# A change to a kernel

A Trainium2 kernel in Tile. Each change is traced through the code before it is run; then its result is given, and at the end why.

## The inputs

From the reference program:

~~~python
D_MODEL = 1024
BATCH = 1
SEQ = 2048
DEPTH = 2
CONV_WIDTH = D_MODEL // 2
CONV_HEADS = 8
CONV_K = 3
POOL_WIDTH = D_MODEL // 2
POOL_WINDOWS = (2, 4, 8, 16)
POOL_GROUPS = len(POOL_WINDOWS)
POOL_GROUP_DIM = POOL_WIDTH // POOL_GROUPS
MIX_WIDTH = CONV_WIDTH + POOL_WIDTH
IN_COLS = 4 * CONV_WIDTH + 2 * POOL_WIDTH
NORM_EPS = 1e-6
kernel_name = "hybrid_shortconv_pool_parallel_adaln"
_drawn_inputs = setup_inputs
def setup_inputs(seed: int = 0) -> dict:
    key = jax.random.key(seed)
    ks = jax.random.split(key, 12)
    f32 = jnp.float32
    x = jax.random.normal(ks[0], (BATCH, SEQ, D_MODEL), f32)
    c = jax.random.normal(ks[1], (BATCH, D_MODEL), f32)
    w_ada = jax.random.normal(ks[2], (DEPTH, D_MODEL, 3 * D_MODEL), f32) * D_MODEL ** -0.5
    b_ada = 0.01 * jax.random.normal(ks[3], (DEPTH, 3 * D_MODEL), f32)
    g_pre = 1.0 + 0.02 * jax.random.normal(ks[4], (DEPTH, D_MODEL), f32)
    w_in = jax.random.normal(ks[5], (DEPTH, D_MODEL, IN_COLS), f32) * D_MODEL ** -0.5
    w_conv = jax.random.normal(ks[6], (DEPTH, CONV_K, CONV_WIDTH), f32) * CONV_K ** -0.5
    w_pool = jax.random.normal(ks[7], (DEPTH, POOL_GROUPS, POOL_GROUP_DIM, POOL_GROUP_DIM), f32) * POOL_GROUP_DIM ** -0.5
    pool_scale = 1.0 + 0.1 * jax.random.normal(ks[8], (DEPTH, POOL_WIDTH), f32)
    w_out = jax.random.normal(ks[9], (DEPTH, MIX_WIDTH, D_MODEL), f32) * MIX_WIDTH ** -0.5
    g_post = 1.0 + 0.02 * jax.random.normal(ks[10], (DEPTH, D_MODEL), f32)
    return {"x": x, "c": c, "w_ada": w_ada, "b_ada": b_ada, "g_pre": g_pre, "w_in": w_in,
            "w_conv": w_conv, "w_pool": w_pool, "pool_scale": pool_scale,
            "w_out": w_out, "g_post": g_post}
def setup_inputs(seed=0):
    import zlib
    import numpy as np
    out = dict(_drawn_inputs(seed))
    spreads = {}
    factors = {'b_ada': 2.823, 'g_post': 3.656}
    for name, (base, spread) in spreads.items():
        noise = np.random.default_rng([zlib.crc32(name.encode()), seed]).standard_normal(out[name].shape)
        drawn = base * np.exp(spread * noise) if base else spread * noise
        out[name] = __import__('jax').numpy.asarray(drawn.astype(out[name].dtype))
    for name, factor in factors.items():
        out[name] = (out[name] * factor).astype(out[name].dtype)
    return out
~~~

## The kernel

This version passes the check below. Parts that the changes do not touch are left out, as marked.

~~~python
from contextlib import ExitStack, contextmanager
import concourse.bass as bass
import concourse.tile as tile
from concourse import mybir
from concourse._compat import with_exitstack
F32 = mybir.dt.float32
F32R = mybir.dt.float32r
AF = mybir.ActivationFunctionType
ALU = mybir.AluOpType
P = 128
D = 1024
T = 2048
DEPTH = 2
KT = D // P
KH = KT // 2
HS = 512
# ... lines 17 to 19 left out
NCG = 4
# ... lines 21 to 26 left out
EXTRA = (2, 6)
@with_exitstack
def trunk(ctx: ExitStack, tc: tile.TileContext, xt, c, wada, vec, rcp, win, wupt, wpool, wout, out):
    nc = tc.nc
    const = ctx.enter_context(tc.tile_pool(name="const", bufs=1))
    slots = ctx.enter_context(tc.tile_pool(name="slots", bufs=1))
    held = {}
    @contextmanager
    def working(t, r, n, w, v):
        with ExitStack() as st:
            for name, bufs in (("t", t), ("r", r), ("l", n), ("w", w), ("v", v)):
                if bufs:
                    held[name] = st.enter_context(tc.tile_pool(name=name + str(t), bufs=bufs, reuse_waits="tile"))
# ... lines 40 to 42 left out
    psa = ctx.enter_context(tc.tile_pool(name="psa", bufs=2, space=bass.MemoryType.PSUM))
    def tmp(name, dtype=F32):
        return held["t"].tile([P, HALO + TB], dtype, tag="t", name=name)
    def half(name, dtype=F32):
        return held["r"].tile([P, HS], dtype, tag="r", name=name)
    def landing(name, dtype=F32):
        return held["l"].tile([P, HS], dtype, tag="l", name=name)
    def slot(i, shape, name, dtype=F32R):
        return slots.tile(shape, dtype, tag=f"q{i}", name=name)
# ... lines 52 to 54 left out
        return psa.tile([P, HS], F32, tag="aux", name=name)
# ... lines 56 to 69 left out
        nc.gpsimd.memset(hz[l], 0.0)
        nc.gpsimd.memset(hu[l], 0.0)
    wu = {
        (l, g): dram.tile([P, KT, P], F32, name=f"wu{l}_{g}") for l in range(DEPTH) for g in range(NCG)
    }
    x1 = [dram.tile([P, KT, TB], F32, name=f"x1_{b}") for b in range(NB)]
    yin = {(l, b): dram.tile([P, KT, TB], F32, name=f"yin{l}_{b}") for l in range(DEPTH) for b in range(NB)}
    late = [dram.tile([P, KH, 3, HS], F32, name=f"late{n}") for n in range(DEPTH * NB)]
    sums = {
        (l, n): dram.tile([P, 2, 4, KH * P], F32R, name=f"sums{l}_{n}") for l in range(DEPTH) for n in range(3 * NCG)
    }
    ysp = {
        (l, b): dram.tile([P, KT, TB], F32, name=f"ysp{l}_{b}") for l in range(DEPTH) for b in range(NB)
    }
    epsc = const.tile([P, 1], F32, name="epsc")
    nc.vector.memset(epsc, EPS)
    E2, E1 = 0.7, 1.22
    class Work:
        def __init__(self):
            self.q = []
        def run(self, us):
            while us > 0 and self.q:
                try:
                    c = next(self.q[0])
                except StopIteration:
                    self.q.pop(0)
                    continue
                if c is None:
                    break
                us -= c
            return us
        def drain(self):
# ... lines 102 to 140 stand in the diff
            nc.scalar.copy(hi, src)
        else:
            e_hi.tensor_copy(hi, src)
        e_lo.tensor_tensor(lo, src, hi.bitcast(F32), op=ALU.subtract)
    class Weights:
        def __init__(self, src, places, raw=None):
            self.src, self.places, self.raws, self.ws = src, places, {}, {}
            self.raw = raw or (lambda: held["w"].tile([P, HS], F32, tag="w", name="raw"))
            self.loaded = self.highs = self.settled = 0
        def load(self, upto):
            while self.loaded < min(upto, len(self.src)):
                m = self.loaded
                self.raws[m] = self.raw()
                nc.sync.dma_start(self.raws[m].rearrange("p (a b) -> p a b", b=P), self.src[m])
                self.loaded += 1
        def high(self, upto):
            self.load(upto)
            while self.highs < min(upto, len(self.src)):
                m = self.highs
                self.ws[m] = slot(self.places[m % len(self.places)], [P, 2, KH, P], "ws")
                nc.scalar.copy(self.ws[m][:, 0], self.raws[m].rearrange("p (a b) -> p a b", b=P))
                self.highs += 1
        def settle(self, upto):
            us = 0
            self.high(upto)
            while self.settled < min(upto, len(self.src)):
                m = self.settled
                t, raw = self.ws[m], self.raws.pop(m).rearrange("p (a b) -> p a b", b=P)
                nc.vector.tensor_tensor(t[:, 1], raw, t[:, 0].bitcast(F32), op=ALU.subtract)
                self.settled += 1
                us += E2
            return us
    def load_first(src, dst, raw, defer):
        raw = raw.rearrange("p (a b) -> p a b", b=P)
        nc.sync.dma_start(raw, src)
        parts = [
            lambda n=n: split(raw[:, n * KH : (n + 1) * KH], dst[n][:, 0], dst[n][:, 1], nc.scalar, nc.gpsimd)
# ... lines 178 to 180 left out
        defer.append(parts[1])
# ... lines 182 to 197 left out
    def ada_task(l, j):
        w = []
        def load():
            for n in range(2):
                w.append(landing("adaw"))
# ... lines 203 to 219 left out
    def rsqrt_steps(ps, n, r):
        v = half("rs_v")[:, :n]
        a = half("rs_a")[:, :n]
        nc.scalar.activation(a, ps, AF.Ln, bias=epsc)
        nc.scalar.activation(v, ps, AF.Identity, bias=epsc)
# ... lines 225 to 228 left out
    def rsqrt_short(ps, n, r, between=None):
        for i, _ in enumerate(rsqrt_steps(ps, n, r)):
            if i == 0 and between is not None:
                between()
        return r
    def mean_split(acc):
        ah, al = half("ah", F32R), half("al", F32R)
        split(acc, ah, al, nc.scalar, nc.vector)
        return ah, al
    def mean_mm(parts):
        ps = aux("ps_stat")
        for i in range(2):
            nc.tensor.matmul(ps, lhsT=ones, rhs=parts[i], start=i == 0, stop=i == 1)
        return ps
    def add_square(accs, s, src):
        if s not in accs:
            accs[s] = half("acc")
            nc.scalar.activation(accs[s], src, AF.Square)
            return 0
        q = half("sq")
        nc.scalar.activation(q, src, AF.Square)
        nc.vector.tensor_tensor(accs[s], accs[s], q, op=ALU.add)
        return E2
    def x_src(l, k, o, n):
        if l == 0:
            return xt[k * P : (k + 1) * P, o : o + n]
        return x1[o // TB][:, k, o % TB : o % TB + n]
    def x_pair(l, q, o, n):
        if l == 0:
            return xt[2 * q * P : 2 * (q + 1) * P, o : o + n].rearrange("(k p) t -> p k t", p=P)
        return x1[o // TB][:, 2 * q : 2 * q + 2, o % TB : o % TB + n]
    def out_dst(k, o, n, m=1):
        return out[k * P : (k + m) * P, o : o + n]
    xstat = {}
    ry = {}
    def x_stat_task(b, s, k, accs, later):
        t = []
        def load():
            t.append(landing("xin"))
            nc.sync.dma_start(t[0], x_src(0, k, b * TB + s * HS, HS))
# ... lines 269 to 275 stand in the diff
            if not first:
                nc.vector.tensor_tensor(accs[s], accs[s], q, op=ALU.add)
                yield E2
            if k == KT - 1:
                yield from stat_steps(accs.pop(s), (0, b, s), later)
        return load, steps, E2 * ((k > 0) + (k == KT - 1))
    def stat_steps(acc, key, later):
        ah, al = half("ah", F32R), half("al", F32R)
# ... lines 284 to 291 stand in the diff
    def prenorm_lo(hi, lo, l, k, u):
        nc.vector.scalar_tensor_tensor(lo, u, mod[:, l, k : k + 1], hi.bitcast(F32), op0=ALU.add, op1=ALU.subtract)
    PASSES = ((0, 0), (0, 1), (1, 0))
    def mm_k(ws, ps, rhs, k, first, last, passes=PASSES, end=(1, 0)):
        for wi, ri in passes:
            for s in range(len(ps)):
                nc.tensor.matmul(
                    ps[s],
                    lhsT=ws[k // KH][:, wi, k % KH, :],
                    rhs=rhs(k, ri, s),
                    start=first and (wi, ri) == PASSES[0],
                    stop=last and (wi, ri) == end,
                )
    wp = {}
    def load_wpool(l):
        wp[l] = const.tile([P, NCG, P], F32, tag="wp", name="wp")
        nc.sync.dma_start(wp[l], wpool[l])
    def mix_task(l, g, n, later):
        raw = []
        def load():
            raw.append(landing("wupt"))
            nc.sync.dma_start(raw[0].rearrange("p (a b) -> p a b", b=P), wupt[l, g][:, n * KH : (n + 1) * KH])
        def steps():
            ps = aux("ps_wu")
# ... lines 316 to 327 stand in the diff
    PAIR_OF = {"A": ("ua", "ca"), "P": ("up", "gp"), "B": ("ba", "ga")}
# ... lines 329 to 342 stand in the diff
        def steps():
            r0, r1 = [t.bitcast(F32) for t in rs]
            x, xh = pair(half("s13", F32R)), pair(half("s13h", F32R))
            xf = x.bitcast(F32)
            tt = nc.vector.tensor_tensor
            a21, a11, a22, a12 = r0[:, 0], r0[:, 1], r1[:, 0], r1[:, 1]
            tt(xf[:, 0], a21, a22, op=ALU.add)
            tt(xf[:, 1], a11, a21, op=ALU.subtract)
            tt(r0[:, 1], xf[:, 0], a11, op=ALU.subtract)
            tt(r1[:, 1], a12, r0[:, 1], op=ALU.subtract)
            yield 4 * 0.4
            yield None
            nc.scalar.copy(xh, xf)
            for t in rs:
                nc.scalar.copy(t[:, 0], t.bitcast(F32)[:, 1])
            yield None
            tt(x, xf, xh.bitcast(F32), op=ALU.subtract)
            for t in rs:
                tt(t[:, 1], t.bitcast(F32)[:, 1], t.bitcast(F32)[:, 0], op=ALU.subtract)
            dst = sums[l, n]
            nc.gpsimd.dma_start(dst[:, 0, 0:4:2, cols].bitcast(F32), xh.bitcast(F32))
            nc.gpsimd.dma_start(dst[:, 1, 0:4:2, cols].bitcast(F32), xf)
            for m in range(2):
                nc.gpsimd.dma_start(dst[:, :, 1 + 2 * m, cols].bitcast(F32), rs[m].bitcast(F32))
            yield E2 + 0.8
        return load, steps, E2 + 2.4
    START_ORDER = [("ua", 0), ("ua", 1)] + [(kind, i) for i in range(2) for kind in ("ca", "ba", "ga")]
    START_ORDER += [(kind, i) for i in range(2) for kind in ("up", "gp")]
    START_ORDER += [(kind, i) for i in range(2, NCG) for kind in ("ua", "up", "ca", "gp", "ba", "ga")]
    IN_ORDER = [(kind, i) for i in range(NCG) for kind in ("ua", "up", "ca", "gp", "ba", "ga")]
    def windows(l, b, g, u):
        nc.vector.tensor_copy(hu[l][:, g, :], u[:, TB : TB + HALO])
        cur, w = u, 1
        while w < WINDOWS[g]:
            nxt = tmp("win")
# ... lines 378 to 382 left out
        if b == 0:
            e = half("edge")[:, :HALO]
# ... lines 385 to 400 left out
    class Later:
        def __init__(self):
            self.now, self.q = 0, []
        def __call__(self, n, f):
            self.q.append((self.now + n, f))
# ... lines 406 to 411 left out
        def flush(self):
            while self.q:
                self.tick()
    def in_phase(l, b, hrhs, tasks, later, started, yplaces, wplaces):
# ... lines 416 to 418 left out
        def put_y(k, t, o, n):
            for h in halves(o, n):
                d = y[k][h // HS] = slot(yplaces[k][h // HS], [P, 2, HS], "y")
                nc.scalar.copy(d[:, 0], t[:, h - o : h - o + HS])
# ... lines 423 to 427 left out
        def use_up(g, o, n, pss):
            u = tmp("u")
            nc.vector.tensor_copy(u[:, :HALO], hu[l][:, g, :])
            for h, ps in zip(halves(o, n), pss):
                nc.scalar.copy(u[:, HALO + h : HALO + h + HS], ps)
            yield 0.2
            us[g] = yield from windows(l, b, g, u)
        def use_gp(g, o, n, pss):
            m = us[g]
            sg = tmp("sgp")[:, :TB]
# ... lines 438 to 443 left out
        def use_ua(i, o, n, pss):
            if o == 0:
                usb[i] = tmp("ua")
            for h, ps in zip(halves(o, n), pss):
                nc.scalar.copy(usb[i][:, h : h + HS], ps)
            yield None
        def use_ca(i, o, n, pss):
            if o == 0:
                zt[i] = tmp("z")
                ct[i] = tmp("cv")
# ... lines 454 to 466 left out
        def use_ga(i, o, n, pss):
            t = ct[i][:, o : o + n]
            sg = tmp("sga")[:, :n]
# ... lines 470 to 476 left out
        order = START_ORDER
        pss, wss, other_half = started
        first = len(wss)
        work = Work()
        mixes = [mix_task(l, 0, n, later) for n in range(2)]
        for load, _, _ in mixes:
            load()
        ws = Weights([w_src(l, *order[n], h) for n in range(first, len(order)) for h in range(2)], wplaces)
        uses = [use[order[n][0]](order[n][1], 0, HS, [pss[n]]) for n in range(first)]
        for _ in range(5):
            next(other_half)
        next(uses[0])
        next(uses[1])
        next(uses[2])
        for _ in other_half:
            pass
        for steps in uses:
            for _ in steps:
                pass
        for part in (range(0, 3), range(3, first)):
            ps1 = {n: bank("ps_in") for n in part} if part[0] == 0 else {}
            for n, k in [(n, k) for k in range(KT) for n in part] if ps1 else [(n, k) for n in part for k in range(KT)]:
                if n not in ps1:
                    ps1[n] = bank("ps_in")
                    work.run(5)
                if n == 4 and k == 0:
                    for _, steps, _ in mixes:
                        for _ in steps():
                            pass
                mm_k(wss[n], [ps1[n]], lambda k, ri, s_: hrhs(k, ri, 1), k, k == 0, k == KT - 1)
                if part[0]:
                    later.tick()
                    work.run(0.6)
                if k == KT - 1:
                    kind, i = order[n]
                    work.q.append(use[kind](i, HS, HS, [ps1[n]]))
                if n == 4 and k == KT - 1:
                    ws.load(2)
                if n == 5 and k == KT - 1:
                    ws.high(1)
                    ws.load(3)
                if n == 6:
                    if k == 3:
                        ws.settle(1)
# ... lines 521 to 527 stand in the diff
            m = 2 * (n - first)
            for k in range(KT):
                mm_k([ws.ws[m], ws.ws[m + 1]], ps, hrhs, k, k == 0, k == KT - 1)
                later.tick()
                free = 1.25
                hh = m + k // KH
                if k % KH == 0:
                    ws.high(hh + 3)
                    ws.load(hh + 5)
                if k % KH == 1:
                    free -= ws.settle(hh + 3)
                free = work.run(free)
                if free > 0:
                    bg.run(free + 1)
            work.q.append(use[kind](i, 0, TB, ps))
        work.drain()
        bg.drain()
        later.flush()
        return lambda k: y[k]
    PRODUCTS = (
        ("A11", "B11"), ("S2", "T2"), ("S3", "T3"), ("S1", "T1"), ("A12", "B21"), ("A22", "T4"), ("S4", "B22"),
    )
    EARLY = ("B11", "T2", "T3", "T1")
# ... lines 551 to 557 stand in the diff
        ct = {}
        nm = 7 * len(PAIRS)
        pos = {"load": 0, "high": 0, "settle": 0}
        def load(upto):
            while pos["load"] < min(upto, nm):
                m = pos["load"]
                n, (a, _) = m // 7, PRODUCTS[m % 7]
                kind, i = PAIRS[n]
                if a in SUM:
                    ops[m] = slot(ring[m % len(ring)], [P, 2, KH, P], "ws")
                    nc.gpsimd.dma_start(ops[m].rearrange("p a b c -> p a (b c)"), sums[l, n][:, :, SUM[a]])
                else:
                    row, part = QUARTER[a]
                    raws[m] = held["w"].tile([P, HS], F32, tag="w", name="raw")
                    nc.sync.dma_start(
                        raws[m].rearrange("p (a b) -> p a b", b=P), w_src(l, PAIR_OF[kind][row], i, part)
                    )
                pos["load"] += 1
        def high(upto):
            load(upto)
            while pos["high"] < min(upto, nm):
                m = pos["high"]
                if m in raws:
                    ops[m] = slot(ring[m % len(ring)], [P, 2, KH, P], "ws")
                    nc.scalar.copy(ops[m][:, 0], raws[m].rearrange("p (a b) -> p a b", b=P))
                pos["high"] += 1
        def settle(upto):
            us = 0
            high(upto)
            while pos["settle"] < min(upto, nm):
                m = pos["settle"]
                if m in raws:
                    raw = raws.pop(m).rearrange("p (a b) -> p a b", b=P)
                    nc.vector.tensor_tensor(ops[m][:, 1], raw, ops[m][:, 0].bitcast(F32), op=ALU.subtract)
# ... lines 592 to 595 left out
            if k == NCG - 1:
                kept[k] = t
            else:
                nc.gpsimd.dma_start(yin[l, b][:, k], t)
        lo = slice(0, HS)
        hi = slice(HS, TB)
        mult, add = ALU.mult, ALU.add
        tt = nc.vector.tensor_tensor
        def after_a(i, z, second, v, d):
            tt(second[:, hi], v, second[:, hi], op=mult)
            nc.vector.tensor_copy(hz[l][:, i, :], z[:, TB : TB + 2])
            ct[i] = tmp("cv")[:, :TB]
            yield E2 + 0.1
            yield from conv(l, i, ct[i], z, 0, TB)
        def after_b(i, t, second, v):
            tt(t[:, hi], v, t[:, hi], op=mult)
            yield E2
            tt(t, t, second, op=mult)
            put_y(i, t)
            yield E1
        def after_p(i, u, second):
            pd = yield from windows(l, b, i, u)
            pool_gate(l, i, pd, second)
            put_y(NCG + i, pd)
            yield E1
        mix = Work()
        load(LOAD)
        high(HIGH)
        settle(SETTLE)
        for f in fills[:4]:
            f[0]()
        for f in fills[:4]:
# ... lines 628 to 634 stand in the diff
                z = tmp("z")
                nc.vector.tensor_copy(z[:, :2], hz[l][:, i, :])
                second = z[:, 2 : 2 + TB]
            else:
                second = tmp("second")[:, :TB]
            if kind == "P":
                u = tmp("u")
                nc.vector.tensor_copy(u[:, :HALO], hu[l][:, i, :])
            a = c = d = v = None
            for p, (_, hn) in enumerate(PRODUCTS):
                m = 7 * n + p
                load(m + 1 + LOAD)
                ps = bank("ps_in") if p < 4 else (a, c, d)[p - 4]
                for k in range(KH):
                    for wi, ri in PASSES:
                        nc.tensor.matmul(
                            ps, lhsT=ops[m][:, wi, k, :], rhs=h[hn][k][:, ri, :],
                            start=p < 4 and k == 0 and (wi, ri) == (0, 0), stop=k == KH - 1 and (wi, ri) == (1, 0),
                            skip_group_check=p > 3,
                        )
                later.tick()
                free = 2.5
                if n == 0:
                    if p in (0, 1):
                        for f in fills[4 + 4 * p : 8 + 4 * p]:
                            f[1]()
                            free -= E2
                        for f in fills[8 + 4 * p : 12 + 4 * p]:
# ... lines 663 to 669 stand in the diff
                high(m + 1 + HIGH)
                if p == 0:
                    a = ps
                    v = held["v"].tile([P, HS], F32, tag="v", name="v")
                    nc.scalar.copy(v, a)
                elif p == 1:
                    tt(v, ps, v, op=add)
                    free -= E2
                elif p == 2:
                    c = ps
                    tt(second[:, hi], c, v, op=add)
                    free -= E2
                elif p == 3:
                    d = ps
                    tt(second[:, hi], d, second[:, hi], op=add)
                    free -= E2
                elif p == 4 and kind == "P":
                    nc.scalar.copy(u[:, HALO : HALO + HS], a)
                elif p == 5:
                    tt(second[:, lo], c, v, op=add)
                    free -= E2
                    if kind == "A":
                        tt(second[:, lo], a, second[:, lo], op=mult)
                        free -= E2
                    else:
                        nc.scalar.activation(second, second, AF.Silu)
                    if kind == "B":
                        mix.drain()
                        t = ct[i]
                        tt(t[:, lo], a, t[:, lo], op=mult)
                        free -= E2
                elif p == 6:
                    if kind == "P":
                        tt(u[:, HALO + HS :], d, v, op=add)
                        mix.q.append(after_p(i, u, second))
                    else:
                        tt(v, d, v, op=add)
                        mix.q.append(after_a(i, z, second, v, d) if kind == "A" else after_b(i, t, second, v))
                    free -= E2
                free = mix.run(free)
                if (n or p > 3) and n < len(PAIRS) - 1:
                    bg.run(max(free, 0.1))
                if n == len(PAIRS) - 2 and p == 6:
                    bg.drain()
        mix.drain()
        later.flush()
# ... lines 716 to 719 left out
    def y_fills(l, b, yplaces):
        y = [[None] * NH for _ in range(KT)]
        raws = {}
        def load(k, s):
            raws[k, s] = landing("yraw")
            nc.sync.dma_start(raws[k, s], yin[l, b][:, k, s * HS : (s + 1) * HS])
        def settle(k, s, kept):
            t = y[k][s] = slot(yplaces[k][s], [P, 2, HS], "y")
            src = kept[k][:, s * HS : (s + 1) * HS] if k in kept else raws.pop((k, s))
            split(src, t[:, 0], t[:, 1], nc.scalar, nc.vector)
        return y, load, settle
    def out_phase(l, b, y, nl, nb, ws, hplaces, lplaces):
        log_exp()
        h = {name: [None] * KH for name in EARLY + LATE}
# ... lines 734 to 736 left out
        accs = {}
        def place(k, name, it):
            h[name][k] = slot(next(it), [P, 2, HS], "h")
            return h[name][k]
        def settle(t, raw):
            split(raw, t[:, 0], t[:, 1], nc.scalar, nc.vector)
        def operands(k):
            xs = []
            def load():
                for kk in (k, k + KH):
                    xs.append(tmp("xin")[:, :TB])
                    nc.sync.dma_start(xs[-1], x_src(nl, kk, nb * TB, TB))
            def steps():
                a, c = xs
                sh = lambda kk: mod[:, nl, kk : kk + 1]
                for t, kk in ((c, k + KH), (a, k)):
# ... lines 753 to 755 left out
                r1, r3, r2 = [half(n) for n in ("r1", "r3", "r2")]
                nc.scalar.activation(c, c, AF.Identity, bias=sh(k + KH))
# ... lines 758 to 761 left out
                nc.scalar.copy(t1[:, 0], r1)
# ... lines 763 to 767 left out
                nc.scalar.copy(t2[:, 0], r2)
                nc.scalar.copy(t3[:, 0], r3)
# ... lines 770 to 780 left out
                for t, raw in ((t2, r2), (t3, r3)):
                    tt(t[:, 1], raw, t[:, 0].bitcast(F32), op=ALU.subtract)
                    yield E2
            return load, steps, 0
        def evict(j, ps):
            for s in range(NH):
                t = half("yg")
                nc.scalar.activation(t, ps[s], AF.Copy, scale=gg[:, l, j : j + 1])
                nc.gpsimd.dma_start(ysp[l, b][:, j, s * HS : (s + 1) * HS], t)
                first = s not in accs
                if first:
                    accs[s] = half("acc")
                q = accs[s] if first else half("sq")
                nc.scalar.activation(q, ps[s], AF.Square)
                yield None
                if not first:
                    tt(accs[s], accs[s], q, op=ALU.add)
                    yield E2
        def norm():
            for s in range(NH):
                yield from rsqrt_steps(xstat.pop((nl, nb, s)), HS, rn[:, s * HS : (s + 1) * HS])
        rn = tmp("rn")[:, :TB]
        work = Work()
        work.q.append(norm())
        ops = [operands(k) for k in range(KH)]
        ops[0][0]()
        nl_ = 0
        for j in range(KT):
            ps = [bank("ps_out") for _ in range(NH)]
            for n, k in enumerate(range(KT) if j else OUT_ORDER):
                hh = 2 * j + n // KH
                mm_k([ws.ws[2 * j], ws.ws[2 * j + 1]], ps, lambda k, ri, s: y[k][s][:, ri], k, n == 0, n == KT - 1)
                free = 1.25
                if n % KH == 0:
                    ws.high(hh + 3)
                    ws.load(hh + 5)
                if n % KH == 1:
                    free -= ws.settle(hh + 3)
                if n == 6 and j < KH:
                    work.q.append(ops[j][1]())
                    if j + 1 < KH:
                        ops[j + 1][0]()
                work.run(free)
# ... lines 824 to 827 left out
        def fill(n, name, k, it=iter(lplaces)):
            p = next(it)
            def load():
                spare[name, k] = landing("late")
                nc.sync.dma_start(spare[name, k], spill[:, k, n])
            def fin():
                t = h[name][k] = slot(p, [P, 2, HS], "h")
                settle(t, spare.pop((name, k)))
            return load, fin
        fills = [fill(n, name, k) for n, name in enumerate(LATE) for k in range(KH)]
        st = {}
        def opening(p):
# ... lines 840 to 842 left out
            if p == 1:
                st["parts"] = [mean_split(accs.pop(s)) for s in range(NH)]
            if p == 3:
                st["mean"] = [mean_mm(parts) for parts in st["parts"]]
                for s in range(NH):
                    ry[l, b, s] = rsqrt_short(st["mean"][s], HS, half("ry"))
        return h, fills, opening
    def finish_tasks(l, b, later):
        accs = {}
        def task(s, k):
            e = []
            def load():
                e.extend([landing("fin"), landing("fin")])
                nc.sync.dma_start(e[0], ysp[l, b][:, k, s * HS : (s + 1) * HS])
                nc.sync.dma_start(e[1], x_src(l, k, b * TB + s * HS, HS))
            def steps():
# ... lines 859 to 866 left out
                first = s not in accs
                if first:
                    accs[s] = half("xacc")
                q = accs[s] if first else e[0]
# ... lines 871 to 873 left out
                if not first:
                    nc.vector.tensor_tensor(accs[s], accs[s], q, op=ALU.add)
                    yield E2
                if k == KT - 1:
                    yield from stat_steps(accs.pop(s), (l + 1, b, s), later)
            return load, steps, E2 * (2 + (l + 1 < DEPTH) * ((k > 0) + (k == KT - 1)))
        return [task(s, k) for s in range(NH) for k in range(KT)]
    def out_last(l, b, y, ws, spare):
# ... lines 882 to 891 left out
        wide = lambda name, n: tmp(name)[:, :D].rearrange("p (a b) -> p a b", b=n)
        xs0 = []
        for part, (po, n) in enumerate(((0, HS), (HS, HS // 2), (HS + HS // 2, HS // 2))):
            o = n0 + po
            if part == 0:
                yg = [wide("yg", n) for _ in range(4)]
            else:
                yg = [half("yg").rearrange("p (a b) -> p a b", b=n) for _ in range(4)]
            acc = half("yacc")[:, :n]
            xs = []
            pst = aux("ps_stat")[:, :n]
            for j in range(KT):
# ... lines 904 to 907 left out
                for i, k in enumerate(OUT_ORDER if part or j == 0 else range(KT)):
                    if part == 0 and i % KH == 1:
                        ws.settle(2 * j + i // KH + 3)
# ... lines 911 to 914 left out
                    if part == 2 and j == KT - 1 and i == 5:
                        nc.tensor.matmul(pst, lhsT=onesf, rhs=acc, start=True, stop=False)
                if j == 0 and pending:
                    pending.pop()()
                if part == 0 and j == 3:
                    for q in range(4):
                        xs.append(slot(spare[q], [P, 2, n], "xl", F32) if q < 3 else wide("xl", n))
                        nc.sync.dma_start(xs[q], x_pair(l, q, o, n))
                if part == 2 and j == KT - 1:
                    sq = half("sq")[:, :n]
                    nc.scalar.activation(sq, ps, AF.Square)
                    nc.tensor.matmul(pst, lhsT=onesf, rhs=sq, start=False, stop=True)
                elif j == 0:
                    nc.scalar.activation(acc, ps, AF.Square)
                else:
                    sq = half("sq")[:, :n]
                    nc.scalar.activation(sq, ps, AF.Square)
                    nc.vector.tensor_tensor(acc, acc, sq, op=ALU.add)
# ... lines 933 to 936 left out
                if part and j == 3:
                    for q in range(2):
                        t = slot(spare[(2 * (part - 1) + q) % 3], [P, KH, n], "xl", F32)
                        nc.sync.dma_start(t, x1[b][:, 4 * q : 4 * q + 4, po : po + n])
                        xs += [t[:, :2], t[:, 2:]]
            def fin(yg=yg, xs=xs, pst=pst, part=part, acc=acc, n=n, o=o):
                if part < 2:
                    nc.tensor.matmul(pst, lhsT=onesf, rhs=acc, start=True, stop=True)
                r = rsqrt_short(pst, n, half("ry")[:, :n])
                finish(yg, n, o, xs, r)
            pending.append(fin)
        pending.pop()()
    def start(l):
# ... lines 950 to 953 left out
        ct = tmp("c")[:1, :D]
# ... lines 955 to 958 left out
        def load_xs(s, i):
            for q in (2 * i, 2 * i + 1):
                xs[s].append(slot(16 + 2 * s + 8 * i + q % 2, [P, 2, HS], f"x{s}{q}", F32))
# ... lines 962 to 966 left out
        def squares(s, i):
            q = sqs[s]
            e = nc.gpsimd if s else nc.vector
            for k in range(4 * i, 4 * i + 4):
                q.append(half("sq"))
# ... lines 972 to 998 left out
        def load_group(n):
            kind, i = START_ORDER[n]
            wt_ = lambda: tmp("w3", F32R)[:, :D].rearrange("p (a b c) -> p a b c", b=KH, c=P)
            place = ((32, 33), (34, None), (None, None), (20, 21), (28, 29), (22, 23), (30, 31))[n]
            dst = [wt_() if q is None else slot(q, [P, 2, KH, P], "w4") for q in place]
            raw = slot((18, 19, 26, 27)[n - 2], [P, D], "raw", F32) if 2 <= n < 6 else tmp("raw")[:, :D]
            return load_first(win[l, COL[kind] + i], dst, raw, defer)
# ... lines 1006 to 1011 left out
        wt = tmp("wt")[:, :HS]
# ... lines 1013 to 1034 left out
        r = tmp("rn")[:, :HS]
# ... lines 1036 to 1038 left out
        pss.append(aux("ps_in7"))
# ... lines 1040 to 1043 left out
        for n in range(KT):
# ... lines 1045 to 1050 left out
            for g in ((1,), (2, 3), (4, 5), (6,), (), (), (), ())[n]:
                wss.append(load_group(g))
            for _ in range((1, 1, 1, 2, 2, 0, 0, 0)[n]):
                defer.pop(0)()
# ... lines 1055 to 1071 left out
            h0_mm(range(len(wss)), n, his)
            if n == KT - 2:
                parts = half("ah", F32R), half("al", F32R)
                split(sqs[1][3], *parts, nc.scalar, nc.gpsimd)
                st = mean_mm(parts)
        h_lo(0, KT - 1)
        h0_mm(range(len(wss)), KT - 1, los)
        r = tmp("rn")[:, :HS]
        rsqrt_short(st, HS, r)
        def other_half():
            for k in range(KT):
                h_hi(1, k, r)
                if k > 0:
                    h_lo(1, k - 1)
                yield
            h_lo(1, KT - 1)
        return hrhs, (pss, wss, other_half())
    blocks = [(l, b) for l in range(DEPTH) for b in range(NB)]
    PLACED = [(k, n) for k in OUT_ORDER for n in range(NH)]
    E = mybir.EngineType
    yplaces = [[16 + 2 * k, 17 + 2 * k] for k in range(KT)]
    yorder = [p for two in yplaces for p in two]
    wplaces = [32, 33, 34]
    hplaces = list(range(16))
    units = [(n, u) for n in range(3 * NCG) for u in range(2)]
    mine = lambda kinds: [(n, u) for n, u in units if PAIRS[n][0] in kinds]
    def out_weights(l, places, raw=None):
        return Weights([wout[l, j][:, n * KH : (n + 1) * KH] for j in range(KT) for n in range(2)], places, raw)
    with working(9, 4, 4, 3, 0):
        with tc.manual_schedule(engines={E.DVE, E.PE, E.Activation}):
            hrhs, started = start(0)
        with tc.manual_schedule():
            later = Later()
# ... lines 1105 to 1113 stand in the diff
            y0 = in_phase(0, 0, hrhs, tasks, later, started, yplaces, wplaces)
            y = [y0(k) for k in range(KT)]
    with working(5, 8, 6, 3, 2), tc.manual_schedule():
        ws = out_weights(0, wplaces)
        ws.load(3)
        ws.settle(2)
        for n, (l, b) in enumerate(blocks[1:], 1):
            lplaces = yorder[4:]
            h, fills, opening = out_phase(*blocks[n - 1], y, l, b, ws, hplaces, lplaces)
            ring = wplaces[:2] + yorder[:4] + wplaces[2:3]
            hp = {}
            it = iter(hplaces)
            for k in range(KH):
                for name in ("B11", "T1", "T3", "T2"):
                    hp[name, k] = next(it)
            it = iter(lplaces)
            for name in LATE:
                for k in range(KH):
                    hp[name, k] = next(it)
            later = Later()
            tasks = finish_tasks(*blocks[n - 1], later)
            rest = mine("P") + mine("AB")[2 * EXTRA[0] :]
            if (l, b) == (0, 1):
# ... lines 1137 to 1145 stand in the diff
            old = ring
            after = [old[(nu + m) % len(old)] for m in range(len(old))]
            places = [hp[name, k] for name in EARLY for k in range(KH)]
            late_places = [hp[name, k] for name in LATE for k in range(KH)]
            d = dict(zip(PLACED, places))
            yplaces = [[d[k, m] for m in range(NH)] for k in range(KT)]
            y, y_load, y_settle = y_fills(l, b, yplaces)
            last = n + 1 == len(blocks)
            if last:
                ws = out_weights(l, after + late_places[:9], lambda: landing("raw"))
            else:
                ws = out_weights(l, after[:3])
            inner = [(k, m) for k, m in PLACED if k != NCG - 1]
            def close(p):
                def f(kept):
                    if p == 0:
                        for q in inner[:4]:
                            y_load(*q)
                        ws.load(1)
                        return 0
                    for q in inner[4 * p - 4 : 4 * p]:
                        y_settle(*q, kept)
                    for q in inner[4 * p : 4 * p + 4]:
                        y_load(*q)
                    return 2.8 + (ws.settle(p - 2) if p > 2 else 0)
                return f
            closing = {p: close(p) for p in range(5)}
            kept = in_seven(l, b, h, fills, opening, tasks, later, old, closing)
            for m in range(NH):
                y_settle(NCG - 1, m, kept)
            yorder = [p for two in yplaces for p in two]
            wplaces = after[:3]
            hplaces = late_places + after[3:]
            if last:
                out_last(l, b, y, ws, late_places[9:])
def kernel(**inputs):
# ... lines 1182 to 1210 left out
    args = [nc.dram_tensor(k, v.shape, F32, kind="ExternalInput").ap() for k, v in arrays.items()]
    args.append(nc.dram_tensor("yt", (D, T), F32, kind="ExternalOutput").ap())
# ... lines 1213 to 1216 left out
~~~

## The check

Each version is built for the chip and then run in the instruction-level simulator with its race detector on. The run must end, and the outputs must be finite and agree with the reference within bounds. A version can fail by a data race, a semaphore race, a deadlock, NaN or inf, wrong values, a read of memory that it has not written, or a refusal by the build. The simulator fills memory that was never written with NaN and refuses most reads of bytes that still belong to an earlier tile. Tile gives a tile its slot at its first write; tiles of one tag take their slots in the order in which the code first writes them, while other ready work may be reordered; a deadlock over slots is found when the kernel is built. The race detector takes semaphore waits and drains, with what follows from them, as order. Queue order serves between TensorE's matmuls and transposes, except in the row-tile case below; on another engine it does not order a compute instruction's write after an earlier compute instruction's read, whatever the distance. It also counts as data races, when nothing orders them, two engines on one PSUM bank and 32-partition quadrant, reads included; two matmuls from different row tiles of one tiling mode into one bank and quadrant; and two Pool instructions in which different Q7 cores both read or both write the same 16 partitions, the cores being counted from each operand's start partition. A wait on an engine's compute instruction covers its earlier compute instructions. Most reads of SBUF or PSUM bytes last written under another tensor's name are refused, padding included.

## Change 1, to the kernel above

~~~diff
--- before.py
+++ after.py
@@ -102,39 +102,44 @@
             while self.q:
                 self.run(1e9)
     class Paced:
-        def __init__(self, tasks, lead, turns):
-            self.tasks, self.lead, self.turns = list(tasks), lead, turns
+        def __init__(self, tasks, lead, turns, abreast=2):
+            self.tasks, self.lead, self.turns, self.abreast = list(tasks), lead, turns, abreast
             self.left = sum(t[2] for t in self.tasks)
-            self.loaded = self.at = 0
-            self.gen = None
+            self.loaded = self.begun = 0
+            self.active = []
             self.credit = 0.0
-        def prime(self, at):
-            while self.loaded < min(len(self.tasks), at + self.lead + 1):
+        def prime(self, upto):
+            while self.loaded < min(len(self.tasks), upto):
                 self.tasks[self.loaded][0]()
                 self.loaded += 1
         def run(self, free=1e9):
-            self.credit = min(self.credit + self.left / max(1, self.turns), 4.0)
+            self.credit = min(self.credit + self.left / max(1, self.turns), 5.0)
             self.turns -= 1
             if self.turns <= 0:
-                self.credit = 1e9
-            while self.at < len(self.tasks) and self.credit > 0 and free > 0:
-                if self.gen is None:
-                    self.prime(self.at)
-                    self.gen = self.tasks[self.at][1]()
+                self.credit = free = 1e9
+            n = 0
+            while self.credit > 0 and free > 0:
+                if n == len(self.active):
+                    if n == self.abreast or self.begun == len(self.tasks):
+                        break
+                    self.prime(self.begun + 1)
+                    self.active.append(self.tasks[self.begun][1]())
+                    self.begun += 1
+                    self.prime(self.begun + self.lead)
                 try:
-                    c = next(self.gen)
+                    c = next(self.active[n])
                 except StopIteration:
-                    self.gen = None
-                    self.at += 1
+                    self.active.pop(n)
                     continue
                 if c is None:
-                    break
+                    n += 1
+                    continue
                 self.credit -= c
                 self.left -= c
                 free -= c
         def drain(self):
             self.turns = 0
-            while self.at < len(self.tasks):
+            while self.active or self.begun < len(self.tasks):
                 self.run()
     def split(src, hi, lo, e_hi, e_lo):
         if e_hi is nc.scalar:
@@ -269,7 +274,9 @@
         def steps():
             first = s not in accs
             if first:
-                accs[s] = half("acc")
+                if s == 0:
+                    accs["both"] = tmp("acc")
+                accs[s] = accs["both"][:, s * HS : (s + 1) * HS]
             q = accs[s] if first else half("sq")
             nc.scalar.activation(q, t[0], AF.Square)
             yield None
@@ -284,8 +291,10 @@
         nc.scalar.copy(ah, acc)
         yield None
         nc.vector.tensor_tensor(al, acc, ah.bitcast(F32), op=ALU.subtract)
-        later(3, lambda: xstat.update({key: mean_mm((ah, al))}))
         yield E2
+        yield None
+        yield None
+        xstat[key] = mean_mm((ah, al))
     def prenorm_hi(hi, l, k, u, r):
         nc.vector.scalar_tensor_tensor(u, u, apre[:, l, k : k + 1], r, op0=ALU.mult, op1=ALU.mult)
         nc.scalar.activation(hi, u, AF.Identity, bias=mod[:, l, k : k + 1])
@@ -316,12 +325,11 @@
             for k in range(KH):
                 o = slice(k * P, (k + 1) * P)
                 nc.tensor.matmul(ps[:, o], lhsT=raw[0][:, o], rhs=wp[l][:, g, :], start=True, stop=True)
-            def keep():
-                t = half("wk")
-                nc.scalar.copy(t, ps)
-                nc.gpsimd.dma_start(wu[l, g][:, n * KH : (n + 1) * KH], t.rearrange("p (a b) -> p a b", b=P))
-            later(1, keep)
             yield 0.3
+            yield None
+            t = half("wk")
+            nc.scalar.copy(t, ps)
+            nc.gpsimd.dma_start(wu[l, g][:, n * KH : (n + 1) * KH], t.rearrange("p (a b) -> p a b", b=P))
         return load, steps, 0.3
     PAIRS = [(kind, i) for i in range(NCG) for kind in ("P", "A", "B")]
     COL = {"ua": UA, "ba": BA, "ca": CA, "ga": GA, "up": UP, "gp": GP}
@@ -329,14 +337,16 @@
     def w_src(l, kind, i, half=None):
         w = wu[l, i] if kind == "up" else win[l, COL[kind] + i]
         return w if half is None else w[:, half * KH : (half + 1) * KH]
-    def sum_task(l, n, u):
+    def sum_task(l, n, u, wide):
         kind, i = PAIRS[n]
         rs = []
         cols = slice(u * 2 * P, (u + 1) * 2 * P)
         pair = lambda t: t.rearrange("p (a b) -> p a b", b=2 * P)
         def load():
+            if wide:
+                both = tmp("raw01", F32R)
             for h in (0, 1):
-                rs.append(pair(landing(f"raw{h}", F32R)))
+                rs.append(pair(both[:, h * HS : (h + 1) * HS] if wide else landing(f"raw{h}", F32R)))
                 for row in (1, 0):
                     src = w_src(l, PAIR_OF[kind][row], i)[:, h * KH + 2 * u : h * KH + 2 * u + 2]
                     nc.sync.dma_start(rs[h][:, 1 - row].bitcast(F32).rearrange("p (a b) -> p a b", b=P), src)
@@ -521,7 +531,7 @@
                         ws.high(2)
                     if k == KT - 1:
                         ws.settle(2)
-        bg = Paced(tasks, 1, 7 * (len(order) - first) - 4)
+        bg = Paced(tasks, 1, 8 * (len(order) - first) - 6)
         for n in range(first, len(order)):
             kind, i = order[n]
             ps = [bank("ps_in") for _ in range(NH)]
@@ -551,7 +561,7 @@
     LATE = ("B21", "T4", "B22")
     QUARTER = {"A11": (0, 0), "A12": (0, 1), "A22": (1, 1)}
     SUM = {"S1": 0, "S2": 1, "S3": 2, "S4": 3}
-    LOAD, HIGH, SETTLE = 6, 2, 1
+    LOAD, HIGH, SETTLE = 6, 3, 2
     def in_seven(l, b, h, fills, opening, tasks, later, ring, closing):
         ops, raws = {}, {}
         kept = {}
@@ -628,7 +638,7 @@
             f[1]()
         for f in fills[4:8]:
             f[0]()
-        bg = Paced(tasks, 2, nm - 4 - 9)
+        bg = Paced(tasks, 1, nm - 4 - 11)
         for n, (kind, i) in enumerate(PAIRS):
             final = n == len(PAIRS) - 1
             if kind == "A":
@@ -663,7 +673,7 @@
                             f[0]()
                     opening(p)
                     if p == 2:
-                        bg.prime(0)
+                        bg.prime(1)
                 if final and p in closing:
                     free -= closing[p](kept)
                 free -= settle(m + 1 + SETTLE)
@@ -1105,9 +1115,9 @@
             tasks = [mix_task(0, g, n, later) for g in range(1, NCG) for n in range(2)]
             tasks += [ada_task(0, 2 * KT + k) for k in range(KT)]
             tasks += [call_task(lambda: ada_fin(0, 2, 0, KT), 0.3)]
-            tasks += [sum_task(0, n, u) for n, u in units]
+            tasks += [sum_task(0, n, u, True) for n, u in units]
             tasks += [call_task(lambda: load_wpool(1), 0.1)]
-            tasks += [sum_task(1, n, u) for n, u in mine("AB")[: 2 * EXTRA[0]]]
+            tasks += [sum_task(1, n, u, True) for n, u in mine("AB")[: 2 * EXTRA[0]]]
             tasks += [mix_task(1, g, n, later) for g in range(NCG) for n in range(2)]
             accs = {}
             tasks += [x_stat_task(1, s, k, accs, later) for s in range(NH) for k in range(KT)]
@@ -1137,9 +1147,9 @@
                 tasks += [ada_task(1, j) for j in list(range(8, 16)) + list(range(8))]
                 tasks += [call_task(lambda: (ada_fin(1, 1, 0, KT), ada_fin(1, 0, 0, KT)), 0.5)]
                 rest = sorted(rest)
-                tasks += [sum_task(1, n_, u) for n_, u in rest[: 2 * EXTRA[1]]]
+                tasks += [sum_task(1, n_, u, False) for n_, u in rest[: 2 * EXTRA[1]]]
             if (l, b) == (1, 0):
-                tasks = [sum_task(1, n_, u) for n_, u in sorted(rest)[2 * EXTRA[1] :]] + tasks
+                tasks = [sum_task(1, n_, u, False) for n_, u in sorted(rest)[2 * EXTRA[1] :]] + tasks
                 tasks += [ada_task(1, 2 * KT + k) for k in range(KT)]
                 tasks += [call_task(lambda: ada_fin(1, 2, 0, KT), 0.3)]
             nu = 7 * len(PAIRS)
~~~

### Trace

1. Inventory, in the diff's order.
   - `Paced` keeps up to `abreast=2` generators in `active`. Its credit cap becomes 5.0, and past its turns `free` is 1e9 as well.
   - `x_stat_task` moves its accumulators from tag r to one tile of tag t, `accs["both"]`.
   - `stat_steps` runs `mean_mm` itself, after two more `None`s (tag aux).
   - `mix_task` does its copy and store itself.
   - `sum_task` gains `wide`: one t tile replaces two l tiles.
   - Turns change to `8*(len(order)-first)-6` and `nm-4-11`. Lead in `in_seven` is 1, `bg.prime(1)`. HIGH is 3, SETTLE is 2.

2. The new loop by hand. First trip: `active=[]`, n=0, so `prime(1)`, task 0 begins, `prime(2)`. On `None`, n=1, `prime(2)` does nothing, task 1 begins, `prime(3)`. On its `None`, n=2. Then `n == len(self.active)` and `n == self.abreast` break. On StopIteration `pop(n)` keeps n, so the next task takes that place. If the tasks run out, `begun == len(tasks)` breaks. `drain` loops while anything is active, and each call moves every active generator past one `None`, so it ends.

3. Can a younger task overtake an older one? Each call starts at n=0, and index 1 moves only after index 0 has met a `None` in that call. A task of the same kind therefore never gets a segment ahead. For x statistics, tasks k=6 and k=7 stand at `yield None` after their squares. The next call gives 6's add, its end, 7's add, then `accs.pop(s)`. All adds into `accs[s]` precede the split.

4. `accs["both"]`: made only at `if s == 0`, and the list is `for s in range(NH) for k in range(KT)`, so (0,0) comes first. `accs.pop(0)` leaves "both", so (1,0) finds it. Slices are 0:512 and 512:1024 of a tile `[P, HALO + TB]`. The first write is the Square into `accs[s]`; the add and the split read only that half. The HALO tail is never read.

5. `xstat[key] = mean_mm(...)` holds one of psa's two aux tiles until `norm` in the next `out_phase`. The tasks after it in `in_phase` are only x statistics, so the two sums take two aux tiles. Mix tasks before them hold at most two and start a third only after a pop. Both phases end in `bg.drain()`, so `xstat.pop` finds its key. Whether `ada_task` takes aux is left out.

6. `mix_task`: the copy to `wk` and the store now follow a `None`. The first reader is `ws.load(hh+5)`: `up` 1 is order index 10, weight chunks 6 and 7 after first=7. Chunk 6 is loaded at n=8, k=0. During n=7 there are eight chances for `bg.run`; the first emits both products for g=1 if credit allows, the second both stores. Credit per call is about 100/130 or more, above 0.6 for two mixes. Two calls out of eight suffice, and `work` has been emptied before that, but for the second half of `ba` 1. The pre-run mixes are exhausted by `for _ in steps()` before `up` 0 loads as raw chunk 2 (`ws.load(3)`, n=5). That order holds.

7. `sum_task` wide: `both` is written by four DMAs in `load`, two per half, covering both rows of each `pair` view. The views are [128,2,256], the same shape as the landings. `both` is evaluated only under `wide`. DVE reads two SBUF operands from partition 0 each; nothing is new in legality.

8. Tag t in `in_phase`, 9 slots. Two active sums plus one primed make 3. Printed users: `ua`, `z`, `cv`, the pool result, and one gate or window pair while one generator of `work` runs, about 5. That gives 8. `accs["both"]` comes after the last wide sum, with mixes between. The start's `w3` tiles end with the products of n=1 and 2. No overrun shows.

9. Tag r in `in_phase`, 4 slots. A sum writes x in its first segment and xh after the first `None`. Two sums both past their second segment hold 4. `windows` also takes `half("edge")` when b is 0: could that be a fifth, in front of the instructions that free the four? It needs both sums to have met the first `None` in one call. A segment costs 1.6 and credit grows by about 0.9 a call. Typical calls: A pays and goes negative; later A meets `None` and B pays; then A writes xh while B only meets its first `None`; then A pays 1.5 and ends, and only then does B write xh. Held: x, xh, x, and edge as the fourth. Alignment needs credit above 1.6 left over when B starts, with an `up` use emitted just then. The cap of 5.0 allows it after credit has piled up; the printed lines do not force it.

10. Tag l. In `in_phase` (4) mixes and x statistics use one each, three at most. `ada_task` uses two, so two active plus one primed would be six if its left-out steps yield `None`. Even then the sixth load waits on the sync queue for reads on other engines, and weight loads run about two half-steps ahead of their use. The same left-out lines decide whether `ada_fin`, run as the next task, could come before the last ada write. With no `None` in them, a task ends before the next begins, and both are closed.

11. Tag l in `in_seven` (6): sums, finishes and ada use two each; two active plus one primed make 6, which the lead of 1 fits exactly. `fills` finish at p=0 and 1; `bg.prime(1)` comes at p=2. `closing` loads begin at the last pair, after `bg.drain()` at `len(PAIRS) - 2`.

12. Tag r there has 8: `ry` 2, two sums 4, edge 1 make 7. The finish phase has `ry` 2, `xacc` up to 2, ah and al 2, leaving room.

13. HIGH 3 and SETTLE 2: `load(m+7)` places operand m+6 in a ring of 7, whose previous user m-1 has been multiplied. `high` now reaches m+3, still inside. Raw tiles (3) are settled one product earlier, so fewer live. The calls follow `load` and precede use.

14. `sums` readers: in (1,0) the units for n=8 to 11 head the tasks. That is 8 × 3.1, done at about 1 per call in some 26 calls. `load` first needs n=8 at m=51, after about 47 calls. Written in time.

15. Weighing. Order between tasks, DRAM producers, aux, l and ring counts agree with the printed lines. The riskiest new accesses are the r slots under two sums with `edge` (a possible deadlock), and the left-out ada steps. The first is held off by credit that allows one 1.6 segment per call, `self.credit -= c`. The forecast is a pass, with deadlock as the main alternative.

Verdict before the run: it passes the check (chance of passing: 66 in 100).

### Result

The version passed the check. It also gave the right result on a Trainium2 chip.

## Why change 1 passed

A near version deadlocked:

~~~text
DeadlockException: Deadlock detected!
Tile ps_wu_2767 (needed by I-2768, InstMatmult from kernel.py::323) is waiting for a slot of tag 'aux' of pool 'psa' (bufs=2); all of that tag's slots are held by ps_wu_2753, ps_wu_2760.
Tile wupt_2786 (needed by I-2787, InstDMACopy from kernel.py::318) is waiting for a slot of tag 'l' of pool 'l9' (bufs=4); all of that tag's slots are held by wupt_2758, wupt_2765, wupt_2772, wupt_2779.
If the tiles on a line above must be live at the same time, raise bufs= for their tag or give some of them another tag.
  line 1220, in kernel: with tile.TileContext(nc) as tc:
~~~

From that version to this one:

~~~diff
--- before.py
+++ after.py
@@ -275,5 +275,7 @@
             first = s not in accs
             if first:
-                accs[s] = half("acc")
+                if s == 0:
+                    accs["both"] = tmp("acc")
+                accs[s] = accs["both"][:, s * HS : (s + 1) * HS]
             q = accs[s] if first else half("sq")
             nc.scalar.activation(q, t[0], AF.Square)
@@ -290,6 +292,8 @@
         yield None
         nc.vector.tensor_tensor(al, acc, ah.bitcast(F32), op=ALU.subtract)
-        later(3, lambda: xstat.update({key: mean_mm((ah, al))}))
         yield E2
+        yield None
+        yield None
+        xstat[key] = mean_mm((ah, al))
     def prenorm_hi(hi, l, k, u, r):
         nc.vector.scalar_tensor_tensor(u, u, apre[:, l, k : k + 1], r, op0=ALU.mult, op1=ALU.mult)
@@ -322,10 +326,9 @@
                 o = slice(k * P, (k + 1) * P)
                 nc.tensor.matmul(ps[:, o], lhsT=raw[0][:, o], rhs=wp[l][:, g, :], start=True, stop=True)
-            def keep():
-                t = half("wk")
-                nc.scalar.copy(t, ps)
-                nc.gpsimd.dma_start(wu[l, g][:, n * KH : (n + 1) * KH], t.rearrange("p (a b) -> p a b", b=P))
-            later(1, keep)
             yield 0.3
+            yield None
+            t = half("wk")
+            nc.scalar.copy(t, ps)
+            nc.gpsimd.dma_start(wu[l, g][:, n * KH : (n + 1) * KH], t.rearrange("p (a b) -> p a b", b=P))
         return load, steps, 0.3
     PAIRS = [(kind, i) for i in range(NCG) for kind in ("P", "A", "B")]
~~~

The rule is in the code and the message: `psa` has `bufs=2`, and a `ps_wu` tile keeps its slot until its copy has read it. The easiest place to break is a run of mix tasks started in one stretch.

In the near version `later(1, keep)` put the copy off until a later tick, while the generator ended right after `yield 0.3`. `Paced` popped it and began the next mix, with no copy written between. The message shows this: `ps_wu_2753` and `ps_wu_2760` hold both slots, and I-2768 needs `ps_wu_2767`. The wupt ids step by 7, the four matmuls, two tiles and one DMA of a mix, so mixes follow one another directly. With lead 1, `wupt_2758` feeds the blocked third mix, and four landings fill tag `l`. `wupt_2786` is then the seventh mix's, so likely the group of eight, `mix_task(1, g, n, later)`. Which later instruction closes the cycle is not printed.

Now `yield None` stands before `nc.scalar.copy(t, ps)`, inside the generator. A mix leaves `active` only after its copy and store are written, and `abreast` is 2, so a third `ps_wu` always follows a copy in the code.

The kernel before the change also had `later(1, keep)` and passed. A mix there yields no `None`, so neither its single `self.gen` nor its `break` limits a run of mixes; the `break` only ends the call at the first `None` of a task after them. What spared that kernel was not tested.

The trace in hindsight. The forecast was right. Step 5 decided it: mixes "hold at most two and start a third only after a pop". Step 15 ranked tag r above that risk.

Step 5 is false in "Both phases end in `bg.drain()`": `in_seven` drains at `n == len(PAIRS) - 2` and `p == 6`, with one pair still to run.

Steps 6, 13 and 14 recount correctly: 130 turns, chunk 6 at n=8, a ring of 7, 47 calls.

Step 15 is false in "credit that allows one 1.6 segment per call": the code caps credit at 5.0, as step 9 says, and sets it to 1e9 once the turns are spent.

Steps 8, 9 and 10 and part of 5 rest on left-out lines or a guessed credit. The result settles that the t, r and l slots suffice, and that r's alignment does not deadlock the build.

To carry over. When a pacer starts several tasks in one call, check whether the copy that frees a task's PSUM tile is written before the task ends or deferred past it. Count the tiles held over a whole burst against `bufs`.
